# Paired-head attention output matmuls with a reshaped transposed-probability buffer, a regrouped tail for the last query block, and a later broadcast of the FFN gate row

A Trainium2 kernel in Tile, reviewed for correctness before it was run.

## The reference

~~~python
import jax, jax.numpy as jnp
from jax import lax
import numpy as np
D_MODEL = 1024
BATCH = 1
SEQ = 512
DEPTH = 1
D_MIX = D_MODEL
N_HEADS = 8
N_KV_HEADS = 2
HEAD_DIM = 64
D_ATTN = N_HEADS * HEAD_DIM
D_KV = N_KV_HEADS * HEAD_DIM
WINDOW = 128
BLOCK = 128
D_GMLP = D_MIX - D_ATTN
CHUNK = 128
N_GMLP_GROUPS = 8
GMLP_GROUP_DIM = D_GMLP // N_GMLP_GROUPS
D_IN = D_ATTN + 2 * D_KV + 2 * D_GMLP
N_EXPERTS = 16
CAPACITY_FACTOR = 2
D_FF_EXPERT = 2816
EPS = 1e-6
MASK_VALUE = -1e30
kernel_name = "hymba_ec_hybrid_encoder_block"
def rms_norm(x, g):
    xf = x.astype(jnp.float32)
    y = xf * lax.rsqrt(jnp.mean(xf * xf, axis=-1, keepdims=True) + EPS)
    return (y * g.astype(jnp.float32)).astype(x.dtype)
def layer_norm(x, g, b):
    xf = x.astype(jnp.float32)
    mu = jnp.mean(xf, axis=-1, keepdims=True)
    xc = xf - mu
    y = xc * lax.rsqrt(jnp.mean(xc * xc, axis=-1, keepdims=True) + EPS)
    return (y * g.astype(jnp.float32) + b.astype(jnp.float32)).astype(x.dtype)
def modulate(h, shift, scale):
    return h * (1 + scale[:, None, :]) + shift[:, None, :]
def alibi_slopes(n):
    return jnp.exp2(-8.0 * jnp.arange(1, n + 1, dtype=jnp.float32) / n)
def windowed_gqa(q, k, v, sink):
    b, s = q.shape[:2]
    nb = s // BLOCK
    g = N_HEADS // N_KV_HEADS
    qb = q.reshape(b, nb, BLOCK, N_KV_HEADS, g, HEAD_DIM)
    def band(t):
        tp = jnp.pad(t, ((0, 0), (BLOCK, BLOCK), (0, 0), (0, 0)))
        tp = tp.reshape(b, nb + 2, BLOCK, N_KV_HEADS, HEAD_DIM)
        return jnp.concatenate([tp[:, :-2], tp[:, 1:-1], tp[:, 2:]], axis=2)
    kb, vb = band(k), band(v)
    scores = jnp.einsum('bnqkgd,bnskd->bnkgqs', qb, kb).astype(jnp.float32) * (HEAD_DIM ** -0.5)
    blk = jnp.arange(nb)[:, None] * BLOCK
    q_pos = blk + jnp.arange(BLOCK)[None, :]
    k_pos = blk - BLOCK + jnp.arange(3 * BLOCK)[None, :]
    dist = jnp.abs(q_pos[:, :, None] - k_pos[:, None, :])
    valid = (dist <= WINDOW) & (k_pos[:, None, :] >= 0) & (k_pos[:, None, :] < s)
    slopes = alibi_slopes(N_HEADS).reshape(N_KV_HEADS, g)
    scores = scores - slopes[:, :, None, None] * dist[None, :, None, None].astype(jnp.float32)
    scores = jnp.where(valid[None, :, None, None], scores, MASK_VALUE)
    sink_l = sink.astype(jnp.float32).reshape(N_KV_HEADS, g)[:, :, None]
    m = jnp.maximum(scores.max(axis=-1), sink_l)
    p = jnp.exp(scores - m[..., None])
    denom = p.sum(axis=-1) + jnp.exp(sink_l - m)
    probs = (p / denom[..., None]).astype(v.dtype)
    out = jnp.einsum('bnkgqs,bnskd->bnqkgd', probs, vb)
    return out.reshape(b, s, D_ATTN)
def spatial_gating(u, v, ln_g, ln_b, w_s, b_s):
    b, s = v.shape[:2]
    nb = s // CHUNK
    vn = layer_norm(v, ln_g, ln_b).reshape(b, nb, CHUNK, N_GMLP_GROUPS, GMLP_GROUP_DIM)
    z = jnp.einsum('gts,bnsgc->bntgc', w_s, vn) + b_s.T[:, :, None]
    return u * z.reshape(b, s, D_GMLP)
def expert_choice_ffn(h, w_router, w_gate, w_up, w_down):
    b, s, d = h.shape
    cap = CAPACITY_FACTOR * s // N_EXPERTS
    aff = jax.nn.softmax((h @ w_router).astype(jnp.float32), axis=-1)
    gates, idx = lax.top_k(jnp.swapaxes(aff, 1, 2), cap)
    xs = jax.vmap(lambda hb, ib: hb[ib])(h, idx)
    hid = jax.nn.silu(jnp.einsum('becd,edf->becf', xs, w_gate)) * jnp.einsum('becd,edf->becf', xs, w_up)
    out = jnp.einsum('becf,efd->becd', hid, w_down) * gates[..., None].astype(h.dtype)
    return jax.vmap(lambda ob, ib: jnp.zeros((s, d), h.dtype).at[ib.reshape(-1)].add(ob.reshape(-1, d)))(out, idx)
def setup_inputs(seed: int = 0) -> dict:
    key = jax.random.key(seed)
    ks = jax.random.split(key, 24)
    nrm = jax.random.normal
    L, D = DEPTH, D_MODEL
    return {
        "x": nrm(ks[0], (BATCH, SEQ, D), jnp.float32),
        "c": nrm(ks[1], (BATCH, D), jnp.float32),
        "w_ada": nrm(ks[2], (L, D, 6 * D), jnp.float32) * (0.5 * D ** -0.5),
        "b_ada": 0.01 * nrm(ks[3], (L, 6 * D), jnp.float32),
        "norm_pre_mix": 1.0 + 0.1 * nrm(ks[4], (L, D), jnp.float32),
        "norm_post_mix": 1.0 + 0.1 * nrm(ks[5], (L, D), jnp.float32),
        "w_in": nrm(ks[6], (L, D, D_IN), jnp.float32) * D ** -0.5,
        "sink": 0.5 * nrm(ks[7], (L, N_HEADS), jnp.float32),
        "sgu_ln_g": 1.0 + 0.1 * nrm(ks[8], (L, D_GMLP), jnp.float32),
        "sgu_ln_b": 0.01 * nrm(ks[9], (L, D_GMLP), jnp.float32),
        "w_s": nrm(ks[10], (L, N_GMLP_GROUPS, CHUNK, CHUNK), jnp.float32) * CHUNK ** -0.5,
        "b_s": 1.0 + 0.1 * nrm(ks[11], (L, N_GMLP_GROUPS, CHUNK), jnp.float32),
        "norm_out_attn": 1.0 + 0.1 * nrm(ks[12], (L, D_ATTN), jnp.float32),
        "norm_out_gmlp": 1.0 + 0.1 * nrm(ks[13], (L, D_GMLP), jnp.float32),
        "w_out": nrm(ks[14], (L, D_MIX, D), jnp.float32) * D_MIX ** -0.5,
        "norm_pre_ffn": 1.0 + 0.1 * nrm(ks[15], (L, D), jnp.float32),
        "norm_post_ffn": 1.0 + 0.1 * nrm(ks[16], (L, D), jnp.float32),
        "w_router": nrm(ks[17], (L, D, N_EXPERTS), jnp.float32) * D ** -0.5,
        "w_gate": nrm(ks[18], (L, N_EXPERTS, D, D_FF_EXPERT), jnp.float32) * D ** -0.5,
        "w_up": nrm(ks[19], (L, N_EXPERTS, D, D_FF_EXPERT), jnp.float32) * D ** -0.5,
        "w_down": nrm(ks[20], (L, N_EXPERTS, D_FF_EXPERT, D), jnp.float32) * D_FF_EXPERT ** -0.5,
    }
def reference(x, c, w_ada, b_ada, norm_pre_mix, norm_post_mix, w_in, sink, sgu_ln_g, sgu_ln_b,
              w_s, b_s, norm_out_attn, norm_out_gmlp, w_out, norm_pre_ffn, norm_post_ffn,
              w_router, w_gate, w_up, w_down):
    b, s, _ = x.shape
    for l in range(DEPTH):
        mod = jax.nn.silu(c) @ w_ada[l] + b_ada[l]
        shift1, scale1, gate1, shift2, scale2, gate2 = jnp.split(mod, 6, axis=-1)
        h = modulate(rms_norm(x, norm_pre_mix[l]), shift1, scale1)
        proj = h @ w_in[l]
        q, k, v, zg = jnp.split(proj, [D_ATTN, D_ATTN + D_KV, D_ATTN + 2 * D_KV], axis=-1)
        attn = windowed_gqa(q.reshape(b, s, N_HEADS, HEAD_DIM),
                            k.reshape(b, s, N_KV_HEADS, HEAD_DIM),
                            v.reshape(b, s, N_KV_HEADS, HEAD_DIM), sink[l])
        u, vg = jnp.split(jax.nn.gelu(zg), 2, axis=-1)
        gm = spatial_gating(u, vg, sgu_ln_g[l], sgu_ln_b[l], w_s[l], b_s[l])
        mix = jnp.concatenate([rms_norm(attn, norm_out_attn[l]), rms_norm(gm, norm_out_gmlp[l])], axis=-1)
        x = x + gate1[:, None, :] * rms_norm(mix @ w_out[l], norm_post_mix[l])
        h2 = modulate(rms_norm(x, norm_pre_ffn[l]), shift2, scale2)
        y = expert_choice_ffn(h2, w_router[l], w_gate[l], w_up[l], w_down[l])
        x = x + gate2[:, None, :] * rms_norm(y, norm_post_ffn[l])
    return x
_drawn_inputs = setup_inputs
def setup_inputs(seed=0):
    import zlib
    import numpy as np
    out = dict(_drawn_inputs(seed))
    spreads = {}
    factors = {'sink': 6.305, 'sgu_ln_b': 17.039}
    for name, (base, spread) in spreads.items():
        noise = np.random.default_rng([zlib.crc32(name.encode()), seed]).standard_normal(out[name].shape)
        drawn = base * np.exp(spread * noise) if base else spread * noise
        out[name] = __import__('jax').numpy.asarray(drawn.astype(out[name].dtype))
    for name, factor in factors.items():
        out[name] = (out[name] * factor).astype(out[name].dtype)
    return out
~~~

## The kernel before

This version passed the check below.

Parts that the change does not touch are left out, as marked.

~~~python
from contextlib import ExitStack
import concourse.bass as bass
import concourse.tile as tile
from concourse import mybir
from concourse._compat import with_exitstack
F32 = mybir.dt.float32
F32R = mybir.dt.float32r
BF16 = mybir.dt.bfloat16
I32 = mybir.dt.int32
AF = mybir.ActivationFunctionType
OP = mybir.AluOpType
P = 128
S, D = 512, 1024
NB = S // P
KD = D // P
NH, NKV, HD = 8, 2, 64
DA = NH * HD
DKV = NKV * HD
DG = D - DA
NG = 8
DIN = DA + 2 * DKV + 2 * DG
NE = 16
FF = 2816
FH = FF // 2
CAP = 2 * S // NE
EPS = 1e-6
N1, N2, N3, N4 = 6, 3, 3, 1
_SET = dict(dynamic_dma_scratch_size=1024)
NJ = FH // P
LAG = 2
LAST = ((0, 512, (0, 2, 4, 6, 8, 10, 11)), (512, 256, (0, 4, 8, 11)), (768, 256, (0, 4, 8, 11)))
WPL = {0: 1, 1: 5, 2: 3, 3: 0}
ORDER = (0,) * N1 + (1,) * N2 + (2,) * N3 + (3,) * N4
XK = len(ORDER) - KD
MODPE = (0, 1, 2, 3, 5)
SEQ = "d0 m1 q0 d1 m2 d2 m3 q1 d3 m4 q2 d4 m5 q3 d5 m6 q4 d6 m7 q5 d7 q6 q7"
M2 = (0, 0, 1, 1, 3)
M3 = (8, 8, 9, 9, 10)
GN = (None, None, 0, 0)
GS, RS = 23, 21
HIP = (1, 3, 5, 7)
ZC = (5, 6, 10, 12)
XC = (10, 13, 18, 21)
OWS = (5, 6, 4, 4)
TINY = 2.0 ** -126
@with_exitstack
def encoder_block(ctx, tc, x, c, w_ada, b_ada, norm_pre_mix, norm_post_mix, w_in, sink, sgu_ln_g,
# ... lines 48 to 50 left out
    cp = ctx.enter_context(tc.tile_pool(name="cp", bufs=1))
    rs = ctx.enter_context(tc.tile_pool(name="rs", bufs=2))
    sl = ctx.enter_context(tc.tile_pool(name="sl", bufs=N1))
    ps = ctx.enter_context(tc.tile_pool(name="ps", bufs=8, space=bass.MemoryType.PSUM))
    def phase(name, side, bufs=1):
        st = ExitStack()
        return st, st.enter_context(tc.tile_pool(name=name, bufs=bufs, side=side, reuse_waits="tile"))
    closeE, ea = phase("early", "left")
    closeA, at = phase("att", "right")
    def slot(shape, name="s"):
        return sl.tile([P] + shape, F32, name=name, tag="slot")
    def place(i, shape, dt, name):
        return cp.tile([P] + shape, dt, name=name, tag=f"place{i}")
    def bank(name="b"):
        return ps.tile([P, 512], F32, name=name, tag="bank")
# ... lines 66 to 69 left out
    prm = ea.tile([P, 2, P], F32, name="prm")
# ... lines 71 to 80 left out
    x_sb = cp.tile([P, NB, D], F32, name="x_sb")
# ... lines 82 to 85 left out
    for k in range(KD):
# ... lines 87 to 90 left out
        nc.sync.dma_start(t[:, 2048:], w_in[0, k * P:(k + 1) * P, 0:768])
        wq.append((a, t[:, 2048:]))
    w_gu = {}
    def load_gu(s, i):
# ... lines 95 to 98 left out
    def more_loads():
# ... lines 100 to 103 left out
        for g in range(2):
            nc.sync.dma_start(prm[n1:n1 + 4, 1, g * HD:(g + 1) * HD],
                              norm_out_attn[0, g * 256:(g + 1) * 256].rearrange("(j d) -> j d", d=HD))
        prows[1] = n1 + 4
        nsink = at.tile([P, NH], F32, name="nsink")
        nc.sync.dma_start(nsink, sink.to_broadcast([P, NH]))
        wr = cp.tile([P, KD, NE], F32, name="wr")
        nc.sync.dma_start(wr, w_router[0].rearrange("(k p) e -> p k e", p=P))
        sgu = ea.tile([P, 2 * D], F32, name="sgu")
# ... lines 113 to 118 left out
    ident = cp.tile([P, P], F32, name="ident")
# ... lines 120 to 122 left out
    ones = cp.tile([P, 1], F32, name="ones")
    nc.gpsimd.memset(ones, 1.0)
    iota64 = cp.tile([P, CAP], F32, name="iota64")
    nc.gpsimd.iota(iota64, pattern=[[1, CAP]], base=0, channel_multiplier=0,
                   allow_small_or_imprecise_dtypes=True)
    before = cp.tile([P, 3 * P + S], BF16, name="before")
# ... lines 129 to 131 left out
    dist = at.tile([P, 3 * P], BF16, name="dist")
    qs = cp.tile([P, 4], F32, name="qs")
    for h in range(NH):
        nc.gpsimd.memset(qs[h // 4 * 64:h // 4 * 64 + 64, h % 4:h % 4 + 1], -HD ** -0.5 * 2.0 ** (h + 1))
    wsp = cp.tile([P, KD, 32], F32, name="wsp")
    nc.gpsimd.memset(wsp, 0.0)
    fold = cp.tile([P, NE], F32, name="fold")
    def t2k(shape, dt=F32, name="t2"):
        return ea.tile([P] + shape, dt, name=name, tag="t2", bufs=3)
# ... lines 141 to 150 left out
    def rsqrt(dst, v, n):
        i = rs.tile([P, n], I32, name="rs_i", tag=f"rs_i{min(n, 2)}", bufs=2 if n == 1 else 1)
        nc.vector.tensor_scalar(i, v.bitcast(I32), -0.5, float(0x5F3759DF), op0=OP.mult, op1=OP.add)
        h = rs.tile([P, n], F32, name="rs_h", tag=f"rs_h{min(n, 2)}", bufs=2 if n == 1 else 1)
        nc.vector.tensor_scalar(h, v, -0.5, None, op0=OP.mult)
        y = i.bitcast(F32)
        t = rs.tile([P, n], F32, name="rs_t", tag=f"rs_t{min(n, 2)}", bufs=2 if n == 1 else 1)
        for r in range(3):
# ... lines 159 to 163 left out
            o = dst if r == 2 else rs.tile([P, n], F32, name="rs_y", tag=f"rs_y{min(n, 2)}")
# ... lines 165 to 168 left out
    def rms(src, n, junk, dst=None):
        parts = src if isinstance(src, list) else [src]
        ss = rs.tile([P, len(parts)], F32, name="ss", tag=f"ss{len(parts)}")
# ... lines 172 to 175 left out
        v = rs.tile([P, 1], F32, name="vv")
        nc.vector.tensor_scalar(v, ss[:, 0:1], 1.0 / n, EPS, op0=OP.mult, op1=OP.add)
        r = rs.tile([P, 1], F32, name="rr", bufs=4) if dst is None else dst
        rsqrt(r, v, 1)
        return r
    pc = [cp.tile([P, 64], F32, name=f"pc{i}") for i in range(2)]
# ... lines 182 to 189 left out
    cs = cp.tile([P, 8], F32, name="cs")
# ... lines 191 to 196 left out
    junk = ea.tile([P, D], BF16, name="junk")
    ssx = cp.tile([P, NB], F32, name="ssx")
    rx = cp.tile([P, NB], F32, name="rx")
    xT = [place(i, [4, S], F32, "xT") for i in range(2)]
    rxb = ea.tile([P, S], F32, name="rxb")
    def x_cols(b):
        for i in range(2):
# ... lines 204 to 210 left out
            else:
                nc.scalar.activation(o, v, AF.Copy)
    def x_rsqrt(b0, b1):
        v = ssx[:, b0:b1]
        nc.vector.tensor_scalar(v, v, 1.0 / D, EPS, op0=OP.mult, op1=OP.add)
        rsqrt(rx[:, b0:b1], v, b1 - b0)
    def x_norm():
        p = bank("rxp")
        for b in range(NB):
            nc.tensor.transpose(p[:, b * P:(b + 1) * P], rx[:, b:b + 1].to_broadcast([P, P]), ident)
        nc.scalar.activation(rxb, p, AF.Copy)
    s1 = cp.tile([P, 8], F32, name="s1")
    sh1 = cp.tile([P, 8], F32, name="sh1")
# ... lines 224 to 227 left out
    def mod_rows(pm, col, w, n, first, last):
        for j in range(4):
            nc.tensor.matmul(pm[32 * j:32 * j + 32, :n], col.to_broadcast([P, 32]), w[:, j],
                             start=first, stop=last, tile_position=(0, 32 * j))
    def mod_cols(rows, n):
        pt = bank("pt")
        for q in range(n // P):
            nc.tensor.transpose(pt[:, q * P:(q + 1) * P], rows[:, q * P:(q + 1) * P], ident)
        return pt[:, :n].rearrange("p (q j z) -> p q j z", j=4, z=32)[:, :, :, 0]
    def mod1_rows(k):
        pm = bank("pm")
# ... lines 239 to 243 left out
        rows = rs.tile([P, P], F32, name="rows", bufs=1)
        nc.vector.tensor_copy(rows, pm[:, :P])
        m = mod_cols(rows, P)[:, 0]
        ms = rs.tile([P, 2], F32, name="ms")
        nc.vector.reduce_sum(ms, m.rearrange("p (s r) -> p s r", s=2), axis=mybir.AxisListType.X)
# ... lines 249 to 253 left out
    def mod1_acc(k):
        acc1[k] = t = ea.tile([P, 2, P], F32, name="acc1", bufs=2)
# ... lines 256 to 261 left out
    def mod1_cols(k):
# ... lines 263 to 266 left out
        rows = rs.tile([P, P], F32, name="rows", bufs=1)[:64]
        nc.vector.tensor_copy(rows, pm[:64, :P])
        pt = bank("pt")
        nc.tensor.transpose(pt[:, :64], rows, ident[:64, :64])
        mod1_end(k, pt[:, 0:1], pt[:, 32:33])
    def modulate(k):
        hf = t2k([S])
# ... lines 274 to 276 left out
    def wparts():
        return (ea.tile([P, 640], F32R, name="wh", bufs=3), ea.tile([P, 640], F32R, name="wl", bufs=3))
    def split(hi, lo, src):
        nc.scalar.activation(hi, src, AF.Copy)
        nc.gpsimd.tensor_tensor(lo, src, hi.bitcast(F32), op=OP.subtract)
    def mm3(o, ah, al, bh, bl, start, stop):
# ... lines 283 to 304 left out
    def emit(what, k):
# ... lines 306 to 311 left out
        elif what == "q":
            if k == KD - 1:
                for i in range(2):
                    p = bank()
                    for g in range(4):
                        nc.tensor.transpose(p[:, g * P:(g + 1) * P], wst[:, i * 4 + g], ident)
                    nc.scalar.activation(wsT[:, i * 4:(i + 1) * 4], p.rearrange("p (g t) -> p g t", g=4), AF.Copy)
                load_gu("g", 0)
            qkv(k)
            if k == 0:
                more_loads()
                load_gu("g", 1)
    emit("m", 0)
    x_norm()
    for t in SEQ.split():
        emit(t[0], int(t[1]))
    make_dist()
    param_cols(1, prows[1])
    nc.vector.tensor_scalar(nsink, nsink, -1.0, None, op0=OP.mult)
    nc.vector.tensor_tensor(fold, ident[:, 0:16], ident[:, 32:48], op=OP.add)
    for j in (2, 3):
        nc.vector.tensor_tensor(fold, fold, ident[:, 32 * j:32 * j + 16], op=OP.add)
    qk = at.tile([P, 5, S], F32, name="qk")
    qT, kT = qk[:, 0:4], qk[:, 4]
    nc.vector.tensor_copy(kT, qkp[4])
    for m in range(4):
        nc.scalar.activation(qT[:, m], qkp[m], AF.Copy, scale=qs[:, m:m + 1])
    v_sb = at.tile([P, NB, DKV], F32, name="v_sb")
    vT = t2k([S])
    nc.vector.tensor_copy(vT, qkp[5])
    vn = place(0, [NB, DG], F32, "vn")
    us = []
    probs, po = {}, {}
    def attn_scores(n, j):
        k0, k1 = max(0, n - 1), min(NB, n + 2)
        w = (k1 - k0) * P
        off = (k0 - n + 1) * P
        pr = at.tile([P, 2, 3 * P + 1], F32, name="pr", bufs=LAG + 2)
        nc.gpsimd.tensor_copy(pr[:, :, w], nsink.rearrange("p (g j) -> p j g", j=4)[:, j])
        m = rs.tile([P, 2], F32, name="am", bufs=3)
        dn = rs.tile([P, 2], F32, name="dn", bufs=3)
        for g in range(2):
            h = g * 4 + j
            sp = bank("sp")
            nc.tensor.matmul(sp[:, :w], qT[g * 64:(g + 1) * 64, j, n * P:(n + 1) * P],
                             kT[g * 64:(g + 1) * 64, k0 * P:k1 * P], start=True, stop=True)
            nc.vector.tensor_tensor_reduce(out=pr[:, g, :w], in0=sp[:, :w], in1=dist[:, off:off + w],
                                           scale=2.0 ** -(h + 1), scalar=nsink[:, h:h + 1], op0=OP.add, op1=OP.min,
                                           accum_out=m[:, g:g + 1])
            nc.scalar.activation(pr[:, g, :w + 1], pr[:, g, :w + 1], AF.Exp, bias=m[:, g:g + 1], scale=-1.0,
                                 accum_out=dn[:, g:g + 1])
        nc.vector.reciprocal(dn, dn)
        for g in range(2):
            nc.gpsimd.tensor_scalar(pr[:, g, :w], pr[:, g, :w], dn[:, g:g + 1], 0.0, op0=OP.mult, op1=OP.add)
        probs[n, j] = pr
    def attn_out(n, j):
        k0, k1 = max(0, n - 1), min(NB, n + 2)
        w = (k1 - k0) * P
        if j == 0 or (n, j) == (NB - 1, 3):
            po[n, j] = bank("po")
        else:
            po[n, j] = po[n, 0]
        pT = []
        for g in range(2):
            pt = bank("ptr")
            for i in range(k1 - k0):
                nc.tensor.transpose(pt[:, i * P:(i + 1) * P], probs[n, j][:, g, i * P:(i + 1) * P], ident)
            pT.append(at.tile([P, 3 * P], F32, name="pT", tag="pT", bufs=4))
            if g:
                nc.vector.tensor_copy(pT[g][:, :w], pt[:, :w])
            else:
                nc.scalar.activation(pT[g][:, :w], pt[:, :w], AF.Copy)
        for i in range(k1 - k0):
            for g in range(2):
                nc.tensor.matmul(po[n, j][g * HD:(g + 1) * HD, j * P:(j + 1) * P], v_sb[:, k0 + i, g * HD:(g + 1) * HD],
                                 pT[g][:, i * P:(i + 1) * P], start=(i == 0), stop=(i == k1 - k0 - 1))
    mix = {}
    def mix_parts(b, i):
        if (b, i) not in mix:
            mix[b, i] = place("az"[i], [2, 4 * P], F32R, "mix")
        return mix[b, i][:, 0], mix[b, i][:, 1]
    sqs, pva = {}, {}
    rav = cp.tile([P, 3, NB], F32, name="rav")
    ra, rz, vg = (rav[:, i] for i in range(3))
    def attn_end(n, j0, j1):
        mh, ml = mix_parts(n, 0)
        c, p = slice(j0 * P, j1 * P), po[n, j0]
        nc.scalar.activation(mh[:, c], p[:, c], AF.Copy)
        nc.vector.tensor_tensor(ml[:, c], p[:, c], mh[:, c].bitcast(F32), op=OP.subtract)
        if j0 == 0:
            sqs[n] = at.tile([P, S], F32, name="sq") if n < NB - 1 else place("z", [S], F32, "sq")
        nc.scalar.activation(sqs[n][:, c], p[:, c], AF.Square)
    def attn_var(n):
        sq = sqs[n]
        p = bank("pva")
        for j in range(4):
            nc.tensor.matmul(p[:, 0:1], sq[:, j * P:(j + 1) * P], ones, start=(j == 0), stop=(j == 3))
        v = rs.tile([P, 1], F32, name="vv")
        nc.vector.tensor_scalar(v, p[:, 0:1], 1.0 / DA, EPS, op0=OP.mult, op1=OP.add)
        rsqrt(ra[:, n:n + 1], v, 1)
    def gate_norm(b):
        v = vn[:, b]
        st = rs.tile([P, 6], F32, name="st")
        nc.vector.bn_stats(st, v)
        mv = rs.tile([P, 2], F32, name="mv")
        nc.vector.bn_aggr(mv, st)
        nc.vector.tensor_scalar(mv[:, 1:2], mv[:, 1:2], EPS, None, op0=OP.add)
        r = rs.tile([P, 1], F32, name="rln")
        rsqrt(r, mv[:, 1:2], 1)
        nc.vector.tensor_scalar(v, v, mv[:, 0:1], r, op0=OP.subtract, op1=OP.mult)
        nc.gpsimd.tensor_tensor(v, v, lng, op=OP.mult)
        nc.gpsimd.tensor_tensor(v, v, lnb, op=OP.add)
    def spatial():
        for g in range(0, NG, 2):
            pz = bank("pz")
            for r in range(2):
                nc.tensor.matmul(pz[:, r * 256:(r + 1) * 256], wsT[:, g + r], vn[:, :, (g + r) * 64:(g + r + 1) * 64],
                                 start=True, stop=True)
            for r in range(2):
                u = us[0][:, :, (g + r) * 64:(g + r + 1) * 64]
                nc.vector.scalar_tensor_tensor(u, pz[:, r * 256:(r + 1) * 256].rearrange("p (b c) -> p b c", b=NB),
                                               pcol("bs", g + r), u, op0=OP.add, op1=OP.mult)
    def gmlp_var():
        for b in range(NB):
            sumsq(vg[:, b:b + 1], us[0][:, b], ow.tile([P, S], BF16, name="jk"))
        nc.vector.tensor_scalar(vg, vg, 1.0 / DG, EPS, op0=OP.mult, op1=OP.add)
        rsqrt(rz, vg, NB)
    def gmlp_cols(b):
        z = us[0][:, b]
        p = bank("mx")
        for k in range(4):
            nc.tensor.transpose(p[:, k * P:(k + 1) * P], z[:, k * P:(k + 1) * P], ident)
        mh, ml = mix_parts(b, 1)
        nc.scalar.activation(mh, p, AF.Copy)
        nc.vector.tensor_tensor(ml, p, mh.bitcast(F32), op=OP.subtract)
    G0 = cp.tile([P, D], F32, name="G0")
    mods = cp.tile([P, 4, 8], F32, name="mods")
    g1c, sh2, s2, g2c = (mods[:, i] for i in range(4))
    rb = cp.tile([P, NE], F32, name="rb")
    acc = {}
    def mod2(i, kk):
        t = slot([2, D], name="ada2")
        nc.sync.dma_start(t, ada[:, 2 * kk:2 * kk + 2, 2 + i])
        if kk == 0:
            acc[i] = (ea if i < 2 else at).tile([P, D], F32, name="racc")
        for r in range(2):
            k = 2 * kk + r
            if k == 0:
                nc.vector.tensor_scalar(acc[i], t[:, r], cs[:, k:k + 1], None, op0=OP.mult)
            else:
                nc.vector.scalar_tensor_tensor(acc[i], t[:, r], cs[:, k:k + 1], acc[i], op0=OP.mult, op1=OP.add)
    def mod2_cols(i):
        pm = bank("pm2")
        mod_rows(pm, ones, acc[i].rearrange("p (j w) -> p j w", j=4), 256, True, True)
        rows = at.tile([P, 256], F32, name="rows2", tag="pT", bufs=4)
        nc.vector.tensor_copy(rows, pm[:, :256])
        m = mod_cols(rows, 256)
        nc.vector.tensor_tensor(mods[:, i].rearrange("p (j q) -> p q j", j=4), m,
                                pcol("ba", 16 + 8 * i, 8).rearrange("p (j q) -> p q j", j=4), op=OP.add)
        if i == 0:
            nc.vector.tensor_tensor(g1c, g1c, pcol("pom", 0, 8), op=OP.mult)
            spread(G0, g1c)
        elif i == 2:
            nc.vector.tensor_tensor(s2, s2, pcol("npf", 0, 8), op=OP.mult)
            pb = bank("pb")
            for k in range(KD):
                mod_rows(pb, sh2[:, k:k + 1], wr[:, k:k + 1].to_broadcast([P, 4, NE]), NE, k == 0, k == KD - 1)
            nc.vector.tensor_scalar(rb, pb[:, :NE], -1.0, None, op0=OP.mult)
            nc.vector.scalar_tensor_tensor(wsp[:, :, :NE], wr, -1.0, s2.unsqueeze(2).to_broadcast([P, KD, NE]),
                                           op0=OP.mult, op1=OP.mult)
        elif i == 3:
            nc.vector.tensor_tensor(g2c, g2c, pcol("pof", 0, 8), op=OP.mult)
    def spread(dst, cols):
        for i in range(2):
            p = bank("spr")
            for k in range(4):
                kk = i * 4 + k
                nc.tensor.matmul(p[:, k * P:(k + 1) * P], cols[:, kk:kk + 1].to_broadcast([P, P]), ident,
                                 start=True, stop=True)
            nc.scalar.activation(dst[:, i * 512:(i + 1) * 512], p, AF.Copy)
    pacc = {}
    def unit(s, k):
        if k == 0:
            pacc[s] = [bank("p" + s) for _ in range(NB)]
        wh, wl = (w[:, :512] for w in wparts())
        split(wh, wl, w_gu[s, k // 4][:, k % 4])
        for b in range(NB):
            t = slice(b * P, (b + 1) * P)
            mm3(pacc[s][b], hh[k][:, t], hl[k][:, t], wh, wl, k == 0, k == KD - 1)
    def v_rows():
        pv = bank("pv")
        for b in range(NB):
            nc.tensor.transpose(pv[:, b * P:(b + 1) * P], vT[:, b * P:(b + 1) * P], ident)
        nc.vector.tensor_copy(v_sb.rearrange("p b d -> p (b d)"), pv)
    def gelu(s, dst):
        for b in range(NB):
            nc.scalar.activation(dst[:, b], pacc[s][b], AF.Gelu_apprx_tanh)
    for k in range(KD):
        unit("g", k)
        if k == 0:
            v_rows()
        mod2(k // 4, k % 4)
        if k in (0, 3):
            load_gu("u", k // 3)
    gelu("g", vn)
    for k in range(4):
# ... lines 518 to 523 left out
    def out_weights(kk):
        t = slot([2, D], name="wo")
        if kk < 2:
            for g in range(2):
                r0 = g * 256 + kk * P
                nc.sync.dma_start(t[g * HD:(g + 1) * HD], w_out[0, r0:r0 + P, :].rearrange("(j d) f -> d j f", d=HD))
        else:
            nc.sync.dma_start(t, rows_of(w_out[0, kk * 256:(kk + 1) * 256, :]))
        for r in range(2):
# ... lines 533 to 542 left out
            else:
                w = [t[:, 2 * D:2 * D + S] for t in wz] + [ow.tile([P, S], F32R, name="wz7")]
                wo[k] = [(w[0], w[1]), (w[2], w[3])]
                pieces = [(w[0], w[1], slice(0, S)), (w[2], w[3], slice(S, D))]
            for hi, lo, c in pieces:
                if k in HIP:
                    nc.gpsimd.tensor_scalar(hi, t[:, r, c], g, 0.0, op0=OP.mult, op1=OP.add)
                else:
                    nc.scalar.activation(hi, t[:, r, c], AF.Copy, scale=g)
                nc.vector.scalar_tensor_tensor(lo, t[:, r, c], g, hi.bitcast(F32), op0=OP.mult, op1=OP.subtract)
    aff = cp.tile([P, NB, NE], F32, name="aff")
    afs = cp.tile([P, NB, NE], F32, name="afs")
    r2 = cp.tile([P, NB], F32, name="r2")
    pyb, ty, ssy = {}, {}, {}
    def project(b, hf, k0, k1):
        i = k0 // 4
        if k0 % 4 == 0:
            pyb[b, i, hf] = bank("py")
        p = pyb[b, i, hf]
        mh, ml = mix_parts(b, i)
        for k in range(k0, k1):
            wh, wl = wo[k][hf]
            t = slice(k % 4 * P, (k % 4 + 1) * P)
            mm3(p, mh[:, t], ml[:, t], wh, wl, k % 4 == 0, k % 4 == 3)
    def project_z(b, hf):
        project(b, hf, 4, KD)
        ty[b, hf] = ow.tile([P, S], F32, name="ty", bufs=2) if hf else us[0][:, b]
        nc.scalar.activation(ty[b, hf], pyb[b, 1, hf], AF.Copy, scale=rz[:, b:b + 1])
    def residual(b, hf):
        if hf == 0:
            ssy[b] = rs.tile([P, 2], F32, name="ss")
        ss, t = ssy[b], ty[b, hf]
        nc.vector.scalar_tensor_tensor(t, pyb[b, 0, hf], ra[:, b:b + 1], t, op0=OP.mult, op1=OP.add)
        sumsq(ss[:, hf:hf + 1], t, ow.tile([P, S], BF16, name="jk"))
# ... lines 577 to 580 left out
        v = rs.tile([P, 1], F32, name="vv")
        nc.vector.scalar_tensor_tensor(v, ss[:, 1:2], 1.0 / D, ss[:, 0:1], op0=OP.mult, op1=OP.add)
        r = rs.tile([P, 1], F32, name="rr", bufs=4)
# ... lines 584 to 588 left out
    def x2_cols(b):
        xb = x_sb[:, b]
        jk = ow.tile([P, S], BF16, name="jk")
        hTs[b] = hT = ow.tile([P, KD, P], F32, name="hT")
        ss = rs.tile([P, 2], F32, name="ss", tag="ss2")
        for i in range(2):
            sumsq(ss[:, i:i + 1], xb[:, i * S:(i + 1) * S], jk)
        for i in range(2):
# ... lines 597 to 602 left out
            else:
                nc.scalar.activation(hT[:, 0:4], pv, AF.Copy)
        nc.vector.tensor_scalar(ss[:, 0:1], ss[:, 0:1], 1.0 / D, EPS, op0=OP.mult, op1=OP.add)
        v = rs.tile([P, 1], F32, name="vv")
        nc.vector.scalar_tensor_tensor(v, ss[:, 1:2], 1.0 / D, ss[:, 0:1], op0=OP.mult, op1=OP.add)
        rsqrt(r2[:, b:b + 1], v, 1)
    def logits(b):
# ... lines 610 to 612 left out
            for j in range(4):
                nc.tensor.matmul(pl[32 * j:32 * j + 32, :P], wsp[:, 4 * r + j], hT[:, 4 * r + j], start=(r == 0),
                                 stop=(r == 1), tile_position=(0, 32 * j))
        lts[b] = rs.tile([P, P], F32, name="rows", bufs=1)
        nc.vector.tensor_copy(lts[b], pl[:, :P])
    def affinity(b):
        pl2 = bank("pl2")
        nc.tensor.matmul(pl2[:, :NE], lts[b], fold, start=True, stop=True)
        lg = rs.tile([P, NE], F32, name="lg")
        nc.vector.scalar_tensor_tensor(lg, pl2[:, :NE], r2[:, b:b + 1], rb, op0=OP.mult, op1=OP.add)
        mx = rs.tile([P, 1], F32, name="mx")
        nc.vector.tensor_reduce(mx, lg, axis=mybir.AxisListType.X, op=OP.min)
        sm = rs.tile([P, 1], F32, name="sm")
        nc.scalar.activation(lg, lg, AF.Exp, bias=mx, scale=-1.0, accum_out=sm)
        nc.vector.reciprocal(sm, sm)
        nc.vector.tensor_scalar(afs[:, b], lg, sm, 2.0 ** 24, op0=OP.mult, op1=OP.mult)
        nc.vector.tensor_scalar(aff[:, b], lg, sm, None, op0=OP.mult)
    us.append(place(4, [NB, DG], F32, "us"))
    todo, ow, closeO, s2p, wz = {}, None, None, None, []
    def at_step(i, *fs):
        todo.setdefault(i, []).extend(fs)
    def swap():
        nonlocal ow, closeO, s2p
        closeE.close()
        s2p = ctx.enter_context(tc.tile_pool(name="s2p", bufs=N2, side="left", reuse_waits="tile"))
        closeO, ow = phase("outw", "left")
        wz.extend(s2p.tile([P, FF], F32R, name="wz", tag="slot") for _ in range(3))
    for k in range(4):
        at_step(k, (unit, "u", k + 4))
    at_step(4, (gelu, "u", us[0]), (spatial,), (swap,))
    for k in range(4):
        at_step(OWS[k], (out_weights, k))
        at_step(M2[k], (mod2, 2, k))
        at_step(M3[k], (mod2, 3, k))
    at_step(M2[4], (mod2_cols, 2))
    at_step(M3[4], (mod2_cols, 3))
    for k in range(4):
        if GN[k] is not None:
            at_step(GN[k], (gate_norm, k))
    at_step(5, (gmlp_var,))
    for n in range(NB):
        z0, s0 = ZC[n], 4 * n + LAG + 3
        at_step(z0, (gmlp_cols, n))
        at_step(z0 + 1, (project_z, n, 0))
        at_step(z0 + 2, (project_z, n, 1))
        if n < NB - 1:
            at_step(s0, (attn_end, n, 0, 4))
            at_step(s0 + 1, (attn_var, n), (project, n, 0, 0, 4))
            at_step(s0 + 2, (project, n, 1, 0, 4), (residual, n, 0))
            at_step(s0 + 3, (residual, n, 1))
        else:
            at_step(s0 - 1, (attn_end, n, 0, 3))
            at_step(s0, (attn_end, n, 3, 4), (project, n, 0, 0, 3), (attn_var, n), (project, n, 1, 0, 3))
            at_step(s0 + 1, (project, n, 0, 3, 4), (project, n, 1, 3, 4))
            at_step(s0 + 2, (residual, n, 0))
            at_step(s0 + 3, (residual, n, 1))
        x0 = XC[n]
        at_step(x0, (x2_cols, n))
        at_step(x0 + 1 if n else 13, (logits, n))
        at_step(x0 + 2 if n else 14, (affinity, n))
    def gate2():
        nonlocal t3, G1
        t3 = place(3, [2048], F32, "ex")
        G1 = t3[:, D:]
        spread(G1, g2c)
    def rank_part():
        p, r = bank("rt"), rs.tile([P, NB], F32, name="part", bufs=1)
        for b in range(NB - 1):
            nc.tensor.transpose(p[:, b * P:(b + 1) * P], afs[:, b, 0:1].to_broadcast([P, P]), ident)
        for b in range(NB - 1):
            o = (NB - 1 - b) * P
            nc.vector.scalar_tensor_tensor(ty[NB - 1, b % 2][:, :3 * P], p[:, :3 * P], afs[:, b, 0:1], before[:, o:o + 3 * P],
                                           op0=OP.subtract, op1=OP.is_gt, accum_out=r[:, b:b + 1])
        part.extend((p, r))
    t3 = G1 = None
    part = []
    at_step(RS, (rank_part,))
    at_step(GS, (gate2,))
    for i in range(4 * NB + LAG + 8):
        if i < 16:
            attn_scores(i // 4, i % 4)
        if LAG <= i < LAG + 16:
            attn_out((i - LAG) // 4, (i - LAG) % 4)
        for f, *a in todo.get(i, ()):
            f(*a)
        if i == LAG + 15:
            closeA.close()
    closeO.close()
    s4p = ctx.enter_context(tc.tile_pool(name="s4p", bufs=N4, side="left", reuse_waits="tile"))
    s3p = ctx.enter_context(tc.tile_pool(name="s3p", bufs=N3, side="right", reuse_waits="tile"))
    nch = [0]
    def chunk(ap, shape=(FF,)):
        i = nch[0] % len(ORDER)
        nch[0] += 1
        t = (sl, s2p, s3p, s4p)[ORDER[i]].tile([P] + list(shape), F32, name="w", tag="slot")
        for o, i in zip([t[:, h] for h in range(len(ap))], ap) if isinstance(ap, list) else [(t, ap)]:
            nc.sync.dma_start(o, i)
        return t
    t0 = place(4, [2048], F32, "ex")
    t2, t4 = (place(i, [2 * S], F32, "ex") for i in "az")
    hid, scr = t0[:, :FH], t0[:, 1536:2048]
    xsb = [t2[:, i * S:(i + 1) * S] for i in range(2)]
    otb = [t4[:, i * S:(i + 1) * S] for i in range(2)]
    oh, ohr = (t3[:, i * 256:(i + 1) * 256].rearrange("p (b c) -> p b c", b=NB) for i in range(2))
    oh2 = t3[:, S:2 * S].rearrange("p (b a c) -> p b a c", b=NB, a=2)
    XS, GC, OT, Y, rk = {}, {}, {}, [], {}
    def ranks(e, p, dst, rows, c0, c1, junk):
        for b in rows:
            o = (NB - 1 - b) * P
            nc.vector.scalar_tensor_tensor(junk[:, :c1 - c0], p[:, c0:c1], afs[:, b, e:e + 1],
                                           before[:, o + c0:o + c1], op0=OP.subtract, op1=OP.is_gt,
                                           accum_out=dst[:, b:b + 1])
            yield b
    def aff_rows(e, p, blocks):
        for b in blocks:
            nc.tensor.transpose(p[:, b * P:(b + 1) * P], afs[:, b, e:e + 1].to_broadcast([P, P]), ident)
    def route(e):
        rk[e] = rank = rs.tile([P, NB], F32, name="rank")
# ... lines 731 to 748 left out
        for i in range(2):
            for b in range(NB):
                for h in range(2):
                    c0 = h * S + i * 256
                    nc.tensor.matmul(px[i][h * CAP:(h + 1) * CAP, :256], ohr[:, b], x_sb[:, b, c0:c0 + 256],
                                     start=(b == 0), stop=(b == NB - 1))
            nc.scalar.activation(scr[:, i * 256:(i + 1) * 256], px[i][:, :256], AF.Copy)
        for i in range(2):
            pt = bank("pxt")
            for q in range(2):
                c0 = (2 * i + q) * P
                nc.tensor.transpose(pt[:, q * P:(q + 1) * P], scr[:, c0:c0 + P], ident)
            for q in range(2):
                for h in range(2):
                    k, c0 = 4 * h + 2 * i + q, q * P + h * CAP
                    nc.vector.tensor_scalar(xs[:, k], pt[:, c0:c0 + CAP], s2[:, k:k + 1], sh2[:, k:k + 1],
                                            op0=OP.mult, op1=OP.add)
    def route_back(e):
# ... lines 767 to 773 left out
        gc = rs.tile([P, 1], F32, name="gc")
        nc.vector.tensor_copy(gc, pgc[:, 0:1])
        GC[e] = gc
        po = bank("pot")
        for b in range(NB):
            nc.tensor.transpose(po[:, b * P:(b + 1) * P], oh2[:, b].rearrange("p a c -> p (a c)"), ident)
        ot = otb[e % 2]
        nc.scalar.activation(ot, po, AF.Copy)
        OT[e] = ot
    NW = [512, 512, FH - 1024]
    CUT = FH + 512
    KORD = (0, 4, 1, 5, 2, 6, 3, 7)
# ... lines 786 to 791 left out
    def up_proj(e, w, extra=KD):
        pb = [bank("pf") for _ in range(3)]
        ts = {}
        for i, k in enumerate(KORD):
            rows = [w[0, e, kk * P:(kk + 1) * P, :] for kk in KORD[i:i + 2]]
            if i == extra:
                ts[k], ts[KORD[i + 1]] = in_places(rows)
            elif k not in ts:
                t = chunk(rows[0])
                ts[k] = t, t[:, CUT:]
            for n in range(3):
# ... lines 803 to 809 left out
    def hidden(e, between):
# ... lines 811 to 823 left out
        for j0 in range(0, NJ, 4):
            n = min(4, NJ - j0)
            p = bank("pht")
            for j in range(n):
                nc.tensor.transpose(p[:, j * P:(j + 1) * P], hv[:, j0 + j], ident)
            nc.scalar.activation(hT[:, j0:j0 + n], p.rearrange("p (j t) -> p j t", j=4)[:, :n], AF.Copy)
    def y_part(b, h):
        return Y[b // 2][:, b % 2, h * 512:(h + 1) * 512]
    def expert(e, between):
        hidden(e, between)
        pd = bank("pd")
        for h in range(2):
            wd = w_down[0, e, h * FH:(h + 1) * FH, :].rearrange("(p j) d -> p (j d)", j=NJ)
            for q in range(4):
                t = chunk(wd[:, q * FF:(q + 1) * FF])
                o = q * FF
                while o < (q + 1) * FF:
# ... lines 841 to 843 left out
                    nc.tensor.matmul(pd[dh * 64:(dh + 1) * 64, c0:c0 + n], hT[:, j, h * CAP:(h + 1) * CAP],
                                     t[:, o - q * FF:o - q * FF + n], start=(h == 0 and j == 0),
                                     stop=(h == 1 and j == NJ - 1))
                    o += n
        nc.vector.tensor_scalar(oe, pd, GC[e], None, op0=OP.mult)
# ... lines 849 to 851 left out
            for dh in range(2):
                p = bank("pys")
                nc.tensor.matmul(p, OT[e][dh * 64:(dh + 1) * 64, b * P:(b + 1) * P], oe[dh * 64:(dh + 1) * 64, :],
                                 start=True, stop=True)
                yb = y_part(b, dh)
                if e == 0:
                    nc.vector.tensor_copy(yb, p)
                else:
                    nc.vector.tensor_tensor(yb, p, yb, op=OP.add)
    def last_expert(e):
        hidden(e, lambda: route_back(e))
        ssf = rs.tile([P, 3, NB], F32, name="ssf")
        wd = w_down[0, e].rearrange("(h p j) d -> p h j d", h=2, j=NJ)
        def finish(i, c0, w, oe):
            ds = slice(c0, c0 + w)
            for b in range(NB):
                p = bank("pys")
                nc.tensor.matmul(p[:, :w], OT[e][:, b * P:(b + 1) * P], oe, start=True, stop=True)
                yb = Y[b // 2][:, b % 2, ds]
                nc.vector.tensor_tensor(yb, p[:, :w], yb, op=OP.add)
                sumsq(ssf[:, i, b:b + 1], yb, scr[:, :w])
                nc.gpsimd.tensor_tensor(yb, yb, G1[:, ds], op=OP.mult)
        last = None
        for i, (c0, w, cuts) in enumerate(LAST):
            pd = bank("pd")
            for j0, j1 in zip(cuts, cuts[1:]):
                t = chunk([wd[:, h, j0:j1, c0:c0 + w] for h in range(2)], [2, j1 - j0, w])
                for j in range(j0, j1):
                    for h in range(2):
                        nc.tensor.matmul(pd[h * CAP:(h + 1) * CAP, :w], hT[:, j, h * CAP:(h + 1) * CAP],
                                         t[:, h, j - j0], start=(j == 0), stop=(j == NJ - 1))
                if last:
                    finish(*last)
                    last = None
            o = oe[:, :w] if i % 2 else hid[:, :w]
            nc.vector.tensor_scalar(o, pd[:, :w], GC[e], None, op0=OP.mult)
            last = i, c0, w, o
        finish(*last)
        v = rs.tile([P, NB], F32, name="vf")
        nc.vector.tensor_tensor(v, ssf[:, 0], ssf[:, 1], op=OP.add)
        nc.vector.tensor_tensor(v, v, ssf[:, 2], op=OP.add)
        nc.vector.tensor_scalar(v, v, 1.0 / D, EPS, op0=OP.mult, op1=OP.add)
        r = rs.tile([P, NB], F32, name="rf")
        rsqrt(r, v, NB)
        for b in range(NB):
            for c0, c1 in ((0, 256), (256, D)) if b == 0 else ((0, D),):
                f = Y[b // 2][:, b % 2, c0:c1]
                nc.vector.scalar_tensor_tensor(f, f, r[:, b:b + 1], x_sb[:, b, c0:c1], op0=OP.mult, op1=OP.add)
                nc.sync.dma_start(out[0, b * P:(b + 1) * P, c0:c1], f)
    route(0)
    for e in range(NE - 1):
        expert(e, lambda: [route_back(e), route(e + 1)])
    last_expert(NE - 1)
_INS = ['x', 'c', 'w_ada', 'b_ada', 'norm_pre_mix', 'norm_post_mix', 'w_in', 'sink', 'sgu_ln_g', 'sgu_ln_b',
        'w_s', 'b_s', 'norm_out_attn', 'norm_out_gmlp', 'w_out', 'norm_pre_ffn', 'norm_post_ffn', 'w_router',
        'w_gate', 'w_up', 'w_down']
_OUTS = [((1, 512, 1024), 'float32')]
def kernel(**inputs):
    import numpy as _np
    import concourse.bacc as _bacc
    import concourse.tile as _tile
    from concourse import mybir as _mybir
    from concourse.bass_utils import run_bass_kernel_spmd as _run
    nc = _bacc.Bacc("TRN2", target_bir_lowering=False, num_devices=1, **_SET)
    arrays, args = {}, []
    for name in _INS:
        a = _np.ascontiguousarray(inputs[name])
        arrays[f"in_{name}_dram"] = a
        args.append(nc.dram_tensor(f"in_{name}_dram", a.shape, _mybir.dt.from_np(a.dtype), kind="ExternalInput").ap())
    for i, (shape, dtype) in enumerate(_OUTS):
        dt = _mybir.dt.from_np(_np.dtype(dtype))
        args.append(nc.dram_tensor(f"out_{i}_dram", shape, dt, kind="ExternalOutput").ap())
    with _tile.TileContext(nc) as tc:
        encoder_block(tc, *args)
    r = _run(nc, [arrays], core_ids=[0])
    got = tuple(r.results[0][f"out_{i}_dram"] for i in range(len(_OUTS)))
    return got[0]
~~~

## The change

The attention output step now handles heads two at a time. The transposed probabilities of heads j and j+1 sit side by side in one `[P, 3, 2, P]` tile per KV group, so each P·V matmul streams 256 columns and the number of matmuls halves. The `pT` tag keeps its byte size by going from four small slots to two double-width ones, and the last block's tail is split 2+2 heads instead of 3+1 to match. The broadcast of `g2c` into `G1` moves from the end of the mixing phase into expert 0, where it can hide under weight streaming.

~~~diff
--- before.py
+++ after.py
@@ -363,29 +363,33 @@
         nc.vector.reciprocal(dn, dn)
         for g in range(2):
             nc.gpsimd.tensor_scalar(pr[:, g, :w], pr[:, g, :w], dn[:, g:g + 1], 0.0, op0=OP.mult, op1=OP.add)
         probs[n, j] = pr
+    pTs = {}
     def attn_out(n, j):
         k0, k1 = max(0, n - 1), min(NB, n + 2)
-        w = (k1 - k0) * P
-        if j == 0 or (n, j) == (NB - 1, 3):
+        nk = k1 - k0
+        if j == 0 or (n, j) == (NB - 1, 2):
             po[n, j] = bank("po")
         else:
-            po[n, j] = po[n, 0]
-        pT = []
+            po[n, j] = po[n, j - 1]
         for g in range(2):
+            if j % 2 == 0:
+                pTs[g] = at.tile([P, 3, 2, P], F32, name="pT", tag="pT", bufs=2)
             pt = bank("ptr")
-            for i in range(k1 - k0):
+            for i in range(nk):
                 nc.tensor.transpose(pt[:, i * P:(i + 1) * P], probs[n, j][:, g, i * P:(i + 1) * P], ident)
-            pT.append(at.tile([P, 3 * P], F32, name="pT", tag="pT", bufs=4))
+            o, v = pTs[g][:, :nk, j % 2], pt[:, :nk * P].rearrange("p (i q) -> p i q", i=nk)
             if g:
-                nc.vector.tensor_copy(pT[g][:, :w], pt[:, :w])
+                nc.vector.tensor_copy(o, v)
             else:
-                nc.scalar.activation(pT[g][:, :w], pt[:, :w], AF.Copy)
-        for i in range(k1 - k0):
-            for g in range(2):
-                nc.tensor.matmul(po[n, j][g * HD:(g + 1) * HD, j * P:(j + 1) * P], v_sb[:, k0 + i, g * HD:(g + 1) * HD],
-                                 pT[g][:, i * P:(i + 1) * P], start=(i == 0), stop=(i == k1 - k0 - 1))
+                nc.scalar.activation(o, v, AF.Copy)
+        if j % 2:
+            for i in range(nk):
+                for g in range(2):
+                    nc.tensor.matmul(po[n, j][g * HD:(g + 1) * HD, (j - 1) * P:(j + 1) * P],
+                                     v_sb[:, k0 + i, g * HD:(g + 1) * HD], pTs[g][:, i].rearrange("p j q -> p (j q)"),
+                                     start=(i == 0), stop=(i == nk - 1))
     mix = {}
     def mix_parts(b, i):
         if (b, i) not in mix:
             mix[b, i] = place("az"[i], [2, 4 * P], F32R, "mix")
@@ -462,9 +466,9 @@
                 nc.vector.scalar_tensor_tensor(acc[i], t[:, r], cs[:, k:k + 1], acc[i], op0=OP.mult, op1=OP.add)
     def mod2_cols(i):
         pm = bank("pm2")
         mod_rows(pm, ones, acc[i].rearrange("p (j w) -> p j w", j=4), 256, True, True)
-        rows = at.tile([P, 256], F32, name="rows2", tag="pT", bufs=4)
+        rows = at.tile([P, 256], F32, name="rows2", tag="pT", bufs=2)
         nc.vector.tensor_copy(rows, pm[:, :256])
         m = mod_cols(rows, 256)
         nc.vector.tensor_tensor(mods[:, i].rearrange("p (j q) -> p q j", j=4), m,
                                 pcol("ba", 16 + 8 * i, 8).rearrange("p (j q) -> p q j", j=4), op=OP.add)
@@ -660,11 +664,11 @@
             at_step(s0 + 1, (attn_var, n), (project, n, 0, 0, 4))
             at_step(s0 + 2, (project, n, 1, 0, 4), (residual, n, 0))
             at_step(s0 + 3, (residual, n, 1))
         else:
-            at_step(s0 - 1, (attn_end, n, 0, 3))
-            at_step(s0, (attn_end, n, 3, 4), (project, n, 0, 0, 3), (attn_var, n), (project, n, 1, 0, 3))
-            at_step(s0 + 1, (project, n, 0, 3, 4), (project, n, 1, 3, 4))
+            at_step(s0 - 1, (attn_end, n, 0, 2))
+            at_step(s0, (attn_end, n, 2, 4), (project, n, 0, 0, 2), (attn_var, n), (project, n, 1, 0, 2))
+            at_step(s0 + 1, (project, n, 0, 2, 4), (project, n, 1, 2, 4))
             at_step(s0 + 2, (residual, n, 0))
             at_step(s0 + 3, (residual, n, 1))
         x0 = XC[n]
         at_step(x0, (x2_cols, n))
@@ -673,9 +677,8 @@
     def gate2():
         nonlocal t3, G1
         t3 = place(3, [2048], F32, "ex")
         G1 = t3[:, D:]
-        spread(G1, g2c)
     def rank_part():
         p, r = bank("rt"), rs.tile([P, NB], F32, name="part", bufs=1)
         for b in range(NB - 1):
             nc.tensor.transpose(p[:, b * P:(b + 1) * P], afs[:, b, 0:1].to_broadcast([P, P]), ident)
@@ -899,9 +902,9 @@
                 nc.vector.scalar_tensor_tensor(f, f, r[:, b:b + 1], x_sb[:, b, c0:c1], op0=OP.mult, op1=OP.add)
                 nc.sync.dma_start(out[0, b * P:(b + 1) * P, c0:c1], f)
     route(0)
     for e in range(NE - 1):
-        expert(e, lambda: [route_back(e), route(e + 1)])
+        expert(e, lambda: [route_back(e), route(e + 1), e == 0 and spread(G1, g2c)])
     last_expert(NE - 1)
 _INS = ['x', 'c', 'w_ada', 'b_ada', 'norm_pre_mix', 'norm_post_mix', 'w_in', 'sink', 'sgu_ln_g', 'sgu_ln_b',
         'w_s', 'b_s', 'norm_out_attn', 'norm_out_gmlp', 'w_out', 'norm_pre_ffn', 'norm_post_ffn', 'w_router',
         'w_gate', 'w_up', 'w_down']
~~~

## The check

The check is the build for the chip, then a run in the instruction-level simulator with its race detector on. The run must end, and the outputs must be finite and agree with the reference within bounds. The ways it can end:

A. it passes
B. a data race: two accesses to the same memory (SBUF, PSUM or DRAM) that nothing orders, a PSUM bank conflict among them
C. a semaphore race: a wait that different increments can meet, or an increment or clear that is not ordered with a wait and can change what the wait sees
D. deadlock or hang: instructions wait on each other for ever, whether the build finds the cycle, the simulator stops, or the run times out
E. NaN or inf turns up in an output or on the way
F. wrong values: finite, but they differ from the reference by more than the check allows
G. a read of memory that was never written or still holds another tile's data, or an access out of bounds
H. the build refuses the kernel: no space, an operand or instruction that the hardware rules do not allow, or a check of the builder such as low-precision accumulation
I. the chip stops the program with an error

## The review, before the run

**Least trusted: the `pT` slots against `mod2_cols(3)`.**
- The tag drops from four slots to two.
- `pTs[0]` and `pTs[1]` are allocated at even j and written in both trips. They are read only under `if j % 2:`, so between an even trip and the next odd trip both slots are held.
- `mod2_cols` takes a third tile from the same tag: `rows = at.tile([P, 256], F32, name="rows2", tag="pT", bufs=2)`.

The steps, with LAG = 2 and `attn_out((i - LAG) // 4, (i - LAG) % 4)` running before `todo`:
- `M2[4]` = 3 gives index 1, head (0,1). It is odd, so the pair is closed and `rows2` gets a slot.
- `M3[4]` = 10 gives index 8, head (2,0). It is even, so both slots are full, and `mod2_cols(3)` asks for a slot in that same step.

`rows2` can be written only after a `pTs` tile of pair (2,0)/(2,1) is released. That needs the matmuls of `attn_out(2, 1)` at step 11.

Reordering could rescue this if step 11 could run ahead, but the PSUM tag `bank` prevents it:
- After `rows`, `mod_cols(rows, 256)` takes `pt = bank("pt")`, whose first write is a transpose that reads `rows`.
- The `sp` and `ptr` banks of step 11 come later in the same tag, and tiles of one tag are first written in code order.

The cycle is: `rows2` copy → `pT` slot → matmuls of (2,1) → transposes into `ptr` → `bank` order behind `pt` → transpose of `rows2`. More free PSUM banks would not break it. Before the change, `pT` had four slots and each head used two, so `rows2` always found one. The build should report a slot deadlock.

**Other pT traffic.** A new pair waits for the previous pair's matmuls, which come earlier in the code. This is safe. The `mod2_cols` calls for 0 and 1 appear to precede attention, in the omitted lines.

**Capacity.** 4 × 384 × 4 B = 6144 B, and 2 × 768 × 4 B = 6144 B per partition. Unchanged.

**Layouts.** `pTs[g][:, :nk, j % 2]` is `[P, nk, P]` and matches `v`. `pTs[g][:, i]` is `[P, 2, P]` contiguous, so the flattened view has 256 columns in (head, query) order. That matches output columns `(j - 1) * P:(j + 1) * P`. With nk = 2 the third slice is neither written nor read.

**PSUM accumulation.** The two g groups write partitions 0–63 and 64–127, which are separate quadrants. The pair at j = 3 starts after pair j = 1 has finished in that bank. The Trainium skill page "PSUM — Partial Sum Buffer" says a starting matmul clears status bits, not data, so the finished columns survive. An output of 256 fp32 columns fits one bank.

**Last block.** `po[3,0]` and `po[3,1]` share a bank, and `po[3,2]` and `po[3,3]` share another. `attn_end(3, 0, 2)` runs at step 16, after (3,1) finished at step 15. `attn_end(3, 2, 4)` runs at step 17, after (3,3). The `project` ranges 0–2 and 2–4 keep `start` at k = 0 and `stop` at k = 3. Safe.

**G1.** `gate2` still creates `t3`, and `G1` is columns 1024–2047, disjoint from `oh`, `ohr` and `oh2`. It is written once, in expert 0, and first read in `last_expert`. The lambda runs inside its own iteration, so `e` is right. `spread` needs one bank at a time beside the routing, which already needs two. `g2c` lives in the persistent `mods`.

**Numerics.** Each output element sums the same products in the same order, so no change is expected.

Chances: A 10%, B 1%, C 1%, D 83%, E 0.5%, F 1.5%, G 1%, H 1.5%, I 0.5%.

Forecast: D.

## The result

The version deadlocked.

~~~text
DeadlockException: Deadlock detected!
Tile w_2621 (needed by I-2622, InstDMACopy from kernel.py::712) is waiting for a slot of tag 'slot' of pool 's2p' (bufs=3); all of that tag's slots are held by wz_1386, wz_1387, wz_1388.
Tile w_2758 (needed by I-2761, InstDMACopy from kernel.py::792) is waiting for a slot of tag 'place0' of pool 'cp' (bufs=1); all of that tag's slots are held by wo_1512.
Tile w_2759 (needed by I-2762, InstDMACopy from kernel.py::793) is waiting for a slot of tag 'place1' of pool 'cp' (bufs=1); all of that tag's slots are held by wo_1434.
Tile w_2760 (needed by I-2763, InstDMACopy from kernel.py::792) is waiting for a slot of tag 'place5' of pool 'cp' (bufs=1); all of that tag's slots are held by wo_1437.
Tile w_2777 (needed by I-2778, InstDMACopy from kernel.py::712) is waiting for a slot of tag 'slot' of pool 'sl' (bufs=6); all of that tag's slots are held by w_2573, w_2581, w_2589, w_2597, w_2605, w_2613.
Tile pr_2016 (needed by I-2017, InstTensorCopy from kernel.py::350) is waiting for a slot of tag 'pr' (without tag= or offset=, a tile's tag is its name) of pool 'att' (bufs=4); all of that tag's slots are held by pr_1722, pr_1766, pr_1880, pr_1944.
Tile rows2_1799 (needed by I-1800, InstTensorCopy from kernel.py::471) is waiting for a slot of tag 'pT' of pool 'att' (bufs=2); all of that tag's slots are held by pT_1782, pT_1788.
If the tiles on a line above must be live at the same time, raise bufs= for their tag or give some of them another tag.
  line 927, in kernel: with _tile.TileContext(nc) as tc:
~~~

## The repair

A later version passed the same check. Against the failing version:

~~~diff
--- before.py
+++ after.py
@@ -29,19 +29,19 @@
 NJ = FH // P
 LAG = 2
 LAST = ((0, 512, (0, 2, 4, 6, 8, 10, 11)), (512, 256, (0, 4, 8, 11)), (768, 256, (0, 4, 8, 11)))
 WPL = {0: 1, 1: 5, 2: 3, 3: 0}
 ORDER = (0,) * N1 + (1,) * N2 + (2,) * N3 + (3,) * N4
 XK = len(ORDER) - KD
 MODPE = (0, 1, 2, 3, 5)
 SEQ = "d0 m1 q0 d1 m2 d2 m3 q1 d3 m4 q2 d4 m5 q3 d5 m6 q4 d6 m7 q5 d7 q6 q7"
 M2 = (0, 0, 1, 1, 3)
-M3 = (8, 8, 9, 9, 10)
+M3 = (8, 8, 9, 9, 11)
 GN = (None, None, 0, 0)
 GS, RS = 23, 21
 HIP = (1, 3, 5, 7)
 ZC = (5, 6, 10, 12)
 XC = (10, 13, 18, 21)
 OWS = (5, 6, 4, 4)
 TINY = 2.0 ** -126
 @with_exitstack
 def encoder_block(ctx, tc, x, c, w_ada, b_ada, norm_pre_mix, norm_post_mix, w_in, sink, sgu_ln_g,
~~~

## Why

**The lines.** The change gives the tag `pT` two slots and makes each pair of heads hold both. `attn_out` allocates `pTs[0]` and `pTs[1]` only under `if j % 2 == 0:` and reads them only under `if j % 2:`. Both tiles therefore stay live from an even step to the next one. `mod2_cols` draws a third tile from the same tag: `rows = at.tile([P, 256], F32, name="rows2", tag="pT", bufs=2)`.

**Code order.** With `LAG = 2`, step 10 runs `attn_out(2, 0)`, since (10 - 2) = 8 is head (2,0). The `todo` list of step 10 then runs `mod2_cols(3)`, because `M3[4]` is 10. Step 11 runs `attn_out(2, 1)`. In the code:

1. The two `pT` tiles are first written, at step 10. They are the holders.
2. `rows2` is written, later in step 10. It is the waiter.
3. The second halves of the `pT` tiles are written and the matmuls read them, at step 11.

The waiter stands between the holders' first write and their last reads. It needs work that comes after it in the code. The message shows the waiter and the holders: `rows2_1799` waits for tag `pT`, "all of that tag's slots are held by pT_1782, pT_1788".

**Why step 11 cannot go first.** `attn_out(2, 1)` needs no new `pT` slot, so the closing link lies elsewhere. After the `rows` copy, `mod_cols` takes `pt = bank("pt")`, whose first write is a transpose that reads `rows`. The `ptr` banks of step 11 belong to the same tag `bank` and come later. Tiles of one tag are first written in code order, so those transposes wait behind a transpose that waits for `rows2`.

The message prints no line for the tag `bank`. This link follows from the ordering rule and is not printed. The `pr` line agrees with it. A `pr` tile is released two steps after it is made, by the transposes in `attn_out`. If step 10's `attn_out` has finished and step 11's has not, the four `pr` slots hold steps 9 to 12 and step 13 waits. That fits the numbers: `pr_1722` and `pr_1766` come before `pT_1782`, and `pr_1880` and `pr_1944` come after `rows2_1799`. Those two could take slots because a `pr` tile's first write is a GPSIMD copy that needs no bank.

**The other lines of the message** are work further on. The `wz` and `wo` tiles are held for projections scheduled later, and the waiting `w_` tiles are expert weights that want their space or the slots of earlier weights.

**Why it worked before.** With four slots, each head took two and read them in the same step. The call at step 3, `M2[4]`, works in both versions: head (0,1) is odd, so its matmuls come before `rows2` in the code.

**The repair.** One line does it: `M3 = (8, 8, 9, 9, 11)`. Step 11 runs `attn_out(2, 1)` before `todo`, so the readers of both holders now come before `rows2`. The pair of step 12 then waits for the matmuls of (2,1) and for the transposes of `rows2`, both in step 11 and so earlier in code. This cures the cycle and does not merely silence the check. The new consumer of `g2c`, `spread(G1, g2c)` in expert 0, is far later, so one step's delay does not matter there.

The 2+2 tail, the 256-column matmuls and the moved `spread` all remain in the passing version. The tail and the `spread` have no part in the fault. The matmuls do: waiting for both heads is what keeps the `pT` tiles live over two steps.

**Not settled.** A third `pT` slot or a tag of its own for `rows2` should also break the cycle, at 3072 bytes per partition for the slot. Not run, and whether the space is there is not shown. The constraint remains in the code: a later move of `M3[4]` or `M2[4]` to a step with an even head should bring it back (not run).

## On a chip

Nothing reached a chip: the exception was raised at the exit of `TileContext`, so no program was built. A program that kept this order of waits by hand would hang, since the Trainium skill page "Debugging Trainium Hangs" names unsatisfiable waits as a usual cause of a kernel hang; that was not run.

## The review in hindsight

The review named the fault, the place and the letter. The deciding step was to count the second user of the tag against the parity of the step: "`M3[4]` = 10 gives index 8, head (2,0). It is even, so both slots are full". Checking `M2[4]` the same way showed why only one of the two scheduled calls is fatal.

It then asked whether reordering could rescue the build. It closed that with the first-write order of the tag `bank`, a link the tool's message does not print. Without that step the full slots alone would have shown only a wait, since `attn_out(2, 1)` needs no new `pT` slot.

The places it declared safe (the tail regrouping, the flattened layout, the shared PSUM bank and the moved `spread`) all stand unchanged in the version that passed.

## What to carry to other kernels

When a change keeps a tile live across several steps and cuts the slots of its tag, list every other user of that tag and place each one in code order. A user that falls between the holders' first write and their last read finds no slot if the holders fill the tag. Then check whether the releasing work can run ahead: another shared tag, here the PSUM banks, may fix its order behind the waiter. An unchanged byte total says nothing about this.
